# A change to a kernel

A Trainium2 kernel in raw Bass. Each change is traced through the code before it is run; then its result is given, and at the end why.

## The inputs

From the reference program:

~~~python
D_MODEL = 1024
BATCH = 1
SEQ = 128
DEPTH = 2
DEC_BATCH = 1
DEC_SEQ = 512
PAST_LEN = 128
GRID_W = 64
CONV_W = 256
CONV_K = 31
NA_HEADS = 4
NA_HEAD_DIM = 64
NA_W = NA_HEADS * NA_HEAD_DIM
NA_ROWS_MAX = 8
NA_COLS = 16
NA_QB = 16
NA_KB = NA_QB + NA_COLS
NA_CTX_QB = 128
DN_HEADS = 4
DN_DK = 128
DN_DV = 128
DN_QK_W = DN_HEADS * DN_DK
DN_V_W = DN_HEADS * DN_DV
DN_CONV_K = 5
DN_CHUNK = 64
ROPE_BASE = 10000.0
MIX_W = CONV_W + NA_W + DN_V_W
OFF_CONV = 0
OFF_NA = OFF_CONV + 2 * CONV_W
OFF_DN_QKV = OFF_NA + 3 * NA_W
OFF_DN_Z = OFF_DN_QKV + 2 * DN_QK_W + DN_V_W
OFF_DN_AB = OFF_DN_Z + DN_V_W
PROJ_W = OFF_DN_AB + 4 * DN_HEADS
N_GROUPS = 4
EXPERTS_PER_GROUP = 4
N_EXPERTS = N_GROUPS * EXPERTS_PER_GROUP
TOP_K = 2
D_EXPERT = 256
EPS = 1e-6
NEG_INF = -1e30
kernel_name = "hybrid_conv_natten_deltanet_hmoe_prefix_step"
~~~

The reference program's inputs, by name, type and shape:

~~~text
x_prompt: float32 [1, 128, 1024]
x_sample: float32 [1, 512, 1024]
cache_na_k: float32 [1, 2, 128, 4, 64]
cache_na_v: float32 [1, 2, 128, 4, 64]
state_delta: float32 [1, 2, 2, 4, 128, 128]
c: float32 [1, 1024]
c_ctx: float32 [1024]
w_mod: float32 [2, 1024, 6144]
b_mod: float32 [2, 6144]
g_norm1: float32 [2, 1024]
g_norm2: float32 [2, 1024]
w_in: float32 [2, 1024, 3344]
conv_a_w: float32 [2, 31, 256]
conv_a_b: float32 [2, 256]
ln_a_g: float32 [2, 256]
ln_a_b: float32 [2, 256]
na_rel_bias: float32 [2, 4, 15, 31]
dn_conv_w: float32 [2, 5, 1536]
dn_a_log: float32 [2, 2, 4]
dn_dt_bias: float32 [2, 2, 4]
dn_norm_g: float32 [2, 128]
w_out: float32 [2, 1024, 1024]
router_wg: float32 [2, 1024, 4]
router_bg: float32 [2, 4]
router_we: float32 [2, 1024, 16]
router_be: float32 [2, 16]
w1: float32 [2, 16, 1024, 256]
w3: float32 [2, 16, 1024, 256]
w2: float32 [2, 16, 256, 1024]
g_final: float32 [1024]
~~~

## The kernel

This version passes the check below. Parts that the changes do not touch are left out, as marked.

~~~python
from contextlib import ExitStack
import numpy as np
import concourse.bass as bass
from concourse import mybir
from concourse.alu_op_type import AluOpType as ALU
ACT = mybir.ActivationFunctionType
F32 = mybir.dt.float32
AX = mybir.AxisListType.X
P = 128
L = 2
D = 1024
KD = D // P
TS, TC = 512, 128
T = TS + TC
# ... lines 15 to 22 left out
NE, NG, EPG, FE = 16, 4, 4, 256
# ... lines 24 to 27 left out
CLEN = TS + CPAD + TC
DLEN = TS + DPAD + TC
DST = DLEN + 2
CU, SLEN = CLEN + 2 * CPAD, DLEN + 2 * DPAD
RO, CO = 15, 31
# ... lines 33 to 40 stand in the diff
R_LNG, R_LNB, R_DW, R_NG, R_GF = 128, 130, 132, 192, 193
NROW2 = 201 - 128
G_GLU, G_DN, G_Z, G_QK = 0, 4, 16, 20
G_ATT, G_CTX, G_OUT, G_MOE = 24, 40, 42, 50
G_ALL = G_MOE + KD
NPAIR = ((2 * T + NE * (P - 1)) // P + 1) // 2
NBLK = 2 * NPAIR
C_ID, C_PERM, C_ONE = 0, 128, 256
# ... lines 49 to 53 left out
C_IOTA = C_NEG + GRID
C_SC = C_IOTA + 4
# ... lines 56 to 62 stand in the diff
    c[:, C_ID:C_ID + P] = np.eye(P)
    c[i, C_PERM + (i ^ 32)] = 1.0
    c[:, C_ONE:C_ONE + P] = 1.0
    pos = np.arange(TS)
# ... lines 67 to 84 left out
    c[:, C_IOTA:C_IOTA + 4] = np.arange(4)
    c[:, C_SC] = EPS
    c[:, C_SC + 1] = -0.5 * np.log(DK)
    c[:, C_SC + 2] = 1.0
    c[:, C_THR:C_THR + NCH] = P * np.arange(NCH)
# ... lines 90 to 95 stand in the diff
        self.sem, self.per_layer, self.first = sem, per_layer, first
    def at(self, layer, n):
        return layer * self.per_layer + (n + self.first)
def build(nc, x_prompt, x_sample, cache_k, cache_v, state, c, c_ctx, w_mod, b_mod, g1, g2, w_in, conv_w,
          conv_b, ln_g, ln_b, rel_bias, dn_conv_w, a_log, dt_bias, norm_g, w_out, wg, bg, we, be, w1, w3, w2,
# ... lines 101 to 106 left out
    with ExitStack() as ctx:
        def sb(name, shape):
            return ctx.enter_context(nc.sbuf_tensor(name, shape, F32))
        def signal(name, per_layer, first=0):
            return Signal(ctx.enter_context(nc.semaphore(name)), per_layer, first)
        def heads(ap):
            return ap.rearrange("p (h n) -> p h n", h=4)
        ps = ctx.enter_context(nc.psum_tensor("ps", [P, 8 * 512], F32))
        ring = [sb(f"ring{i}", [P, SLOT]) for i in range(3)]
# ... lines 116 to 119 left out
        tok = sb("tok", [P, 2, NCH, DH * DK])
        zs = sb("zs", [P, DH, T])
        mixA = sb("mixA", [P, 2, CLEN])
        mixb_reg = sb("mixb_reg", [P, 2 * SLEN])
        mixB = mixb_reg[:, 0:2 * T].rearrange("p (t n) -> p t n", t=2)
# ... lines 125 to 131 stand in the diff
        prm = tmp_reg[:, 0:2 * P].rearrange("p (t n) -> p t n", t=2)
        cin_reg = sb("cin_reg", [P, 2 * CU])
        cin = cin_reg[:, :].rearrange("p (t n) -> p t n", t=2)
# ... lines 135 to 148 stand in the diff
        rbias = carve(20)
        wr = carve(KD * 20).rearrange("p (k n) -> p k n", k=KD)
        wab = carve(KD * 16).rearrange("p (k n) -> p k n", k=KD)
        st = carve(16)
        rt = small[:, at[0]:at[0] + 400]
# ... lines 154 to 163 left out
        def bank(b, n=512):
            return ps[:, 512 * b:512 * b + n]
        ident = cst[:, C_ID:C_ID + P]
# ... lines 167 to 199 left out
        blocks = ctx.enter_context(nc.sbuf_tensor("blocks", [P, NBLK + 1], mybir.dt.int32))
        zero = sb("zero", [P, P])
        xload = hreg[:, :].rearrange("p (c d) -> p c d", c=NCH)
        once = {n: ctx.enter_context(nc.semaphore(n)) for n in
# ... lines 204 to 212 stand in the diff
        bias_copied = signal("bias_copied", 16)
        bias_loaded = signal("bias_loaded", 32)
        kvc_loaded = signal("kvc_loaded", 32)
# ... lines 216 to 223 stand in the diff
        norm_ss = signal("norm_ss", 2)
        norm_r = signal("norm_r", 2)
# ... lines 226 to 231 left out
        v_done = signal("v_done", 1)
# ... lines 233 to 251 left out
        att_ptc = signal("att_ptc", 18)
        att_o = signal("att_o", 20)
        att_oc = signal("att_oc", 20)
# ... lines 255 to 311 left out
        xys_zeroed = ctx.enter_context(nc.semaphore("xys_zeroed"))
# ... lines 313 to 316 left out
        up_done = signal("up_done", NBLK, 2)
# ... lines 318 to 321 left out
        y_done = signal("y_done", NBLK, 2)
# ... lines 323 to 326 left out
        act_step = signal("act_step", ACT_STEPS)
# ... lines 328 to 331 left out
        def _(sp):
            sp.dma_start(cst[:, :], consts).then_inc(once["cst_loaded"], 16)
            sp.dma_start(xload[:, 0:4, :], x_sample[0].rearrange("(c p) d -> p c d", p=P)).then_inc(once["first_loaded"], 16)
            sp.dma_start(xload[:, 4, :], x_prompt[0]).then_inc(once["first_loaded"], 16)
            sp.dma_start(prm[0:8, 0, :], c[0].rearrange("(k p) -> k p", p=P)).then_inc(once["first_loaded"], 16)
            sp.dma_start(prm[8:16, 0, :], c_ctx.rearrange("(k p) -> k p", p=P)).then_inc(once["first_loaded"], 16)
            sp.wait_ge(once["pad_ready"], 1)
            for o in (0, GRID + NB):
                sp.dma_start(bias_pad.ap()[:, o:o + GRID], rst[0:GRID, 0:GRID]).then_inc(once["pads_written"], 16)
# ... lines 341 to 382 stand in the diff
                need(blocks_ready, 1)
                sp.sem_inc(once["sp_turns"], 1)
                e = sp.value_load(blocks[0:1, 1:2], min_val=0, max_val=NE - 1)
# ... lines 386 to 393 left out
                with sp.Fori(1, NPAIR) as pr:
                    with sp.If(pr * 2 < in_use):
                        for q in range(2):
                            e = sp.value_load(blocks[0:1, bass.ds(pr * 2 + q, 1)], min_val=0, max_val=NE - 1)
                            sp.wait_ge(up_done.sem, up_done.at(l, q - 1) + pr * 2)
                            up_load(q, e)
                            sp.wait_ge(xg_turned.sem, xg_turned.at(l, q) + pr * 2)
                            xg_load(1 - q, pr * 2 + q + 1)
                            sp.wait_ge(y_done.sem, y_done.at(l, q - 1) + pr * 2)
# ... lines 403 to 410 stand in the diff
                            sp.sem_inc(xg_loaded[q].sem, 16)
            sp.wait_ge(once["y_stored"], 32)
        @block.tensor
        def _(pe):
            mm = nc.tensor.matmul
            turn = nc.tensor.transpose
            pe.sem_inc(gemm_done.sem, 1)
            for s in (xg_turned, up_done, y_done):
                pe.sem_inc(s.sem, 2)
            pe.wait_ge(once["cst_loaded"], 16)
            pe.wait_ge(once["first_loaded"], 64)
            for k in range(KD):
                if k >= 2:
                    pe.wait_ge(once["x_turned"], k - 1)
# ... lines 425 to 427 left out
            turn(bank(4, 16), prm[0:16, 0, :], ident[0:16, 0:16]).then_inc(once["cond_turned"], 1)
            pe.wait_ge(once["x_turned"], KD)
            pe.wait_ge(once["cond_ready"], 1)
# ... lines 431 to 457 stand in the diff
                def norm_sums(n):
# ... lines 459 to 464 left out
                def gemm(g, lhs, rhs, nk=KD, before=None):
                    need(gemm_out[g % 2], g // 2)
                    o = gslot(g % 2)
                    for k in range(nk):
                        if before:
                            before(k)
                        mm(o[:, 0:TS], lhs(k), rhs(k)[:, 0:TS], start=k == 0, stop=k == nk - 1)
                        ins = mm(o[:, TS:T], lhs(k), rhs(k)[:, TS:T], start=k == 0, stop=k == nk - 1)
                    ins.then_inc(gemm_done.sem, 1)
# ... lines 474 to 482 stand in the diff
                                ins = mm(ps[:, 2048 + 256 * t:2304 + 256 * t], hT[:, k, t * P:(t + 1) * P], wt[:, k, :],
                                         start=k == 0, stop=k == KD - 1)
                        ins.then_inc(v_done.sem, 1)
                        continue
                    for m in range(4):
                        gemm(g, lambda k: wt[:, k, m * P:(m + 1) * P], lambda k: hT[:, k, :],
                             before=(lambda k: need(h_ready, k + 1)) if g == 0 else None)
# ... lines 490 to 519 left out
                def scores(i):
# ... lines 521 to 534 left out
                    ins.then_inc(gemm_done.sem, 1)
# ... lines 536 to 542 left out
                def values(i):
                    need(att_ptc, i + 1)
                    src = pT_[i % 2]
# ... lines 546 to 552 stand in the diff
                            for j in range(NCH):
                                va = vna[:, j, 64 * h:64 * h + 64] if j < 4 else kvc[1][:, 64 * h:64 * h + 64]
                                ins = mm(o, va, src[:, P * j:P * (j + 1)], start=j == 0, stop=j == NCH - 1)
                        else:
                            ins = mm(o, vna[:, 4, 64 * h:64 * h + 64], src[:, P * (h % 2):P * (h % 2 + 1)], start=True, stop=True)
                        ins.then_inc(att_o.sem, 1)
                need(kc_copied, 1)
                need(newk_copied, 1)
# ... lines 561 to 571 stand in the diff
                    mm(ps[:, a:a + TS], ones, tmp[:, t % 2, 0:TS], start=True, stop=True)
                    mm(ps[:, a + TS:a + T], ones, tmp[:, t % 2, TS + DPAD:DLEN], start=True, stop=True).then_inc(l2_ss.sem, 1)
                def rope(t):
# ... lines 575 to 577 left out
                    mm(bank(2 * (t % 2)), cst[:, C_PERM:C_PERM + P], dnT[:, t, 0:TS], start=True, stop=True)\
                        .then_inc(rope_mm.sem, 1)
                need(att_ptc, 18)
# ... lines 581 to 595 stand in the diff
                    if t < 2:
# ... lines 597 to 611 left out
                def cols(cc):
                    a = cc * P + (DPAD if cc == 4 else 0)
# ... lines 614 to 620 stand in the diff
                        for h in range(4):
                            gate = gsp[:, chunk(j, d), 4 * d + h:4 * d + h + 1]
                            ins = mm(bank(4 * d)[:, h * P:(h + 1) * P], gate.to_broadcast([P, P]), tri, start=True, stop=True)
# ... lines 624 to 705 left out
                def mix(k):
                    if k < 2:
                        return (mixA[:, k, 0:TS], mixA[:, k, TS + CPAD:CLEN])
                    if k < 4:
                        return (mixB[:, k - 2, 0:TS], mixB[:, k - 2, TS:T])
# ... lines 711 to 720 stand in the diff
                            need(mixc_ready, k - 3)
                        lhs = wt[:, k, (m % 4) * P:(m % 4 + 1) * P]
                        mm(gslot(gg % 2)[:, 0:TS], lhs, mix(k)[0], start=k == 0, stop=k == KD - 1)
                        ins = mm(gslot(gg % 2)[:, TS:T], lhs, mix(k)[1], start=k == 0, stop=k == KD - 1)
                    ins.then_inc(gemm_done.sem, 1)
# ... lines 726 to 732 left out
                pe.sem_inc(once["pe_turns"], 1)
# ... lines 734 to 759 left out
                def block(pr, q):
                    def at(n):
                        def wait(sig, base, step):
# ... lines 763 to 769 stand in the diff
                    ins.then_inc(up_done.sem, 1)
                    turn_block(1 - q, at(q))
                    here(hid_ready, q + 1, 2)
# ... lines 773 to 783 left out
                    ins.then_inc(y_done.sem, 1)
# ... lines 785 to 788 left out
                pe.sem_inc(once["pe_turns"], 1)
                in_use = pe.value_load(blocks[0:1, NBLK:NBLK + 1], min_val=1, max_val=NBLK)
                with pe.Fori(0, NPAIR) as pr:
# ... lines 792 to 794 left out
                    with pe.Else():
                        for sig, n in ((up_done, 0), (xg_turned, 1), (hid_turned, 0), (y_done, 0)):
                            pe.wait_ge(sig.sem, sig.at(l, n) + pr * 2)
                            pe.sem_inc(sig.sem, 2)
                need(comb_done, NCH)
                need(xg_copied, NBLK + 1)
                for k in range(KD):
# ... lines 802 to 804 left out
                    ins.then_inc(gemm_done.sem, 1)
# ... lines 806 to 810 left out
            for k in range(KD):
# ... lines 812 to 814 left out
                for t in range(NCH):
                    ins = turn(gslot(k % 2)[:, t * P:(t + 1) * P], xT[:, k, t * P:(t + 1) * P], ident)
                ins.then_inc(once["y_turned"], 1)
# ... lines 818 to 839 stand in the diff
                    (prm[R_G2:R_G2 + 8, 0, :], g2[l].rearrange("(r p) -> r p", p=P)),
# ... lines 841 to 854 left out
                ]
# ... lines 856 to 861 stand in the diff
                    for k in range(KD):
# ... lines 863 to 882 left out
                for t in range(2):
                    evac(G_GLU + t, dnT[:, 10 + t, 0:T], scale=0.5).then_inc(gemm_out[t].sem, 1)
                for t in range(2):
                    evac(G_GLU + 2 + t, zs[:, t, :], ACT.Tanh, 0.5).then_inc(gemm_out[t].sem, 1)
                def dn_silu_of(t):
# ... lines 888 to 890 left out
                    A_(dnT[:, t, 0:DLEN], tmp[:, t % 2, 0:DLEN], ACT.Silu).then_inc(dn_silu.sem, 1)
                need(pads_zeroed, 1)
                for t in range(12):
# ... lines 894 to 898 left out
                    A_(stage[t % 2][:, 2 * DPAD + TS:2 * DPAD + T], gslot(g % 2)[:, TS:T], ACT.Copy)\
                        .then_inc(gemm_out[g % 2].sem, 1)
# ... lines 901 to 903 left out
                for t in range(4):
                    evac(G_Z + t, zs[:, t, :], ACT.Silu).then_inc(gemm_out[t % 2].sem, 1)
# ... lines 906 to 908 left out
                A_(ab, ps[:, 3584:3664].rearrange("p (c n) -> p c n", c=NCH), ACT.Copy).then_inc(ab_copied.sem, 1)
# ... lines 910 to 912 left out
                for t in range(4):
                    evac(G_QK + t, qkT[:, t, :]).then_inc(gemm_out[t % 2].sem, 1)
                need(v_done, 1)
                A_(vna.rearrange("p t n -> p (t n)"), ps[:, 2048:2048 + NCH * NAW], ACT.Copy).then_inc(v_copied.sem, 1)
# ... lines 917 to 931 left out
                A_(kcT, ps[:, 2048:2048 + 256], ACT.Copy).then_inc(kc_copied.sem, 1)
                need(newk_turned, 1)
                A_(newk, ps[:, 2560:2560 + 256], ACT.Copy).then_inc(newk_copied.sem, 1)
# ... lines 935 to 941 left out
                for t in range(2):
                    need(ln_y, t + 1)
                    A_(mixA[:, t, :], mixA[:, t, :], ACT.Silu).then_inc(mixa_ready.sem, 1)
# ... lines 945 to 956 left out
                def att_copy(i):
# ... lines 958 to 961 left out
                    A_(pT_[i % 2][:, 0:n], ps[:, 2048:2048 + n], ACT.Copy).then_inc(att_ptc.sem, 1)
                def att_store(i):
                    for h in ([i % 4] if i < 16 else [2 * (i - 16), 2 * (i - 16) + 1]):
                        u = i if i < 16 else h + 16
# ... lines 966 to 972 stand in the diff
                        att_probs(i + 1)
                    att_copy(i)
# ... lines 975 to 980 stand in the diff
                            need(l2_ss, t - 1)
# ... lines 982 to 994 left out
                for t in range(8):
                    need(kv_turned, t + 1)
                    A_(tok[:, t // 4, :, P * (t % 4):P * (t % 4 + 1)],
                       ps[:, 2048 + 1024 * (t % 2):2048 + 1024 * (t % 2) + T].rearrange("p (c n) -> p c n", c=NCH),
                       ACT.Copy).then_inc(kv_copied.sem, 1)
# ... lines 1000 to 1003 left out
                for j in range(5):
# ... lines 1005 to 1016 left out
                    for n in range(1, LEV):
                        for d in range(2):
                            need(dn_w, 2 * (LEV - 1) * j + 2 * (n - 1) + d + 1)
                            A_(B[d]["W"], heads(bank(4 * d)), ACT.Copy).then_inc(dn_wc.sem, 1)
# ... lines 1021 to 1041 left out
                A_(lrow, ps[0:20, 3072:3072 + T], ACT.Copy).then_inc(logit_copied.sem, 1)
# ... lines 1043 to 1046 left out
                for c_ in range(NCH):
                    need(ht_turned, c_ + 1)
                    A_(htok[:, c_, :], ps[:, 1024 * (c_ % 2):1024 * (c_ % 2) + D], ACT.Copy).then_inc(ht_copied.sem, 1)
                def wait(pr, sig, base, step):
                    act.wait_ge(sig.sem, sig.at(l, base) + pr * step)
                def copy_tokens(pr, q):
                    wait(pr, xg_turned, q + 1, 2)
                    A_(xgT[q], ps[:, 0:D].rearrange("p (k n) -> p k n", k=KD), ACT.Copy).then_inc(xg_copied.sem, 1)
# ... lines 1055 to 1057 left out
                def block(pr, q):
                    wait(pr, up_done, q + 1, 2)
                    A_(sil, bank(2, FE), ACT.Silu).then_inc(sil_ready.sem, 1)
                    copy_tokens(pr + q, 1 - q)
                    wait(pr, hid_turned, q + 1, 2)
# ... lines 1063 to 1068 stand in the diff
                with act.Fori(0, NPAIR) as pr:
                    with act.If(pr * 2 < in_use):
                        block(pr, 0)
                        block(pr, 1)
                    with act.Else():
                        for sig, n in ((sil_ready, 0), (xg_copied, 1), (hid_copied, 0)):
                            wait(pr, sig, n, 2)
                            act.sem_inc(sig.sem, 2)
                        for q in range(2):
                            wait(pr, ys_stored[q], 0, 16)
                            act.sem_inc(ys_stored[q].sem, 16)
            assert n_step[0] == ACT_STEPS, n_step
            act.wait_ge(gemm_out[0].sem, gemm_out[0].at(L, 0))
            act.wait_ge(gemm_out[1].sem, gemm_out[1].at(L, 0))
# ... lines 1083 to 1097 left out
            act.wait_ge(newkv_stored.sem, 32 * L)
            act.wait_ge(state_stored.sem, 32 * L)
            act.wait_ge(once["y_stored"], 32)
        @block.vector
# ... lines 1102 to 1107 stand in the diff
                V.tensor_copy(xT[:, k, :], gslot(k % 2)).then_inc(once["x_turned"], 1)
            for s in gemm_out:
                dve.sem_inc(s.sem, 1)
            dve.sem_inc(y_out.sem, 2)
            for s in ys_stored:
                dve.sem_inc(s.sem, 16)
            dve.wait_ge(once["x_turned"], KD)
            dve.wait_ge(once["pads_written"], 32)
            for l in range(L):
                n_step = [0]
                def need(sig, n):
                    dve.wait_ge(sig.sem, sig.at(l, n))
                def count(ins):
                    n_step[0] += 1
                    ins.then_inc(dve_step.sem, 1)
                    return n_step[0]
                def step(ins):
                    need(dve_step, count(ins))
                need(gemm_done, 0)
# ... lines 1127 to 1146 stand in the diff
                def norm(n):
                    need(norm_r, n + 1)
# ... lines 1149 to 1152 left out
                for t in range(2):
# ... lines 1154 to 1156 left out
                    V.scalar_tensor_tensor(cin[:, t, 2 * CPAD + TS:2 * CPAD + T], zs[:, t, TS:T], 1.0,
                                           dnT[:, 10 + t, TS:T], ALU.add, ALU.mult).then_inc(conv_in.sem, 1)
                need(conv_in, 2)
                taps = [(k, t) for k in range(CK) for t in range(2)]
                last = [0, 0]
                def conv_tap():
# ... lines 1163 to 1166 left out
                    src = cin[:, t, k:k + CLEN]
# ... lines 1168 to 1172 left out
                for t in range(12):
# ... lines 1174 to 1177 left out
                    for k in range(DCK):
                        w = pT[:, R_DW + 12 * k + t:R_DW + 12 * k + t + 1]
                        src = stage[t % 2][:, k:k + DLEN]
# ... lines 1181 to 1198 left out
                V.tensor_tensor(gsp, ab[:, :, 0:8], row, ALU.add).then_inc(g_abs.sem, 1)
# ... lines 1200 to 1204 left out
                V.tensor_scalar(beta, beta, 0.5, 0.5, ALU.mult, ALU.add).then_inc(g_ready.sem, 1)
# ... lines 1206 to 1222 left out
                def att_scores(i):
# ... lines 1224 to 1228 left out
                    if i < 16:
# ... lines 1230 to 1232 left out
                        V.tensor_scalar(s[:, TS:T], o[:, TS:T], HD ** -0.5, None, ALU.mult).then_inc(gemm_out[gg % 2].sem, 1)
# ... lines 1234 to 1236 left out
                    else:
                        V.tensor_scalar(s[:, 0:P], o[:, 0:P], HD ** -0.5, None, ALU.mult)
                        V.tensor_scalar(s[:, P:2 * P], o[:, TS:T], HD ** -0.5, None, ALU.mult).then_inc(gemm_out[gg % 2].sem, 1)
# ... lines 1240 to 1243 left out
                def att_norm(i):
# ... lines 1245 to 1250 left out
                    else:
                        r = st[:, 12 + 2 * (i % 2):14 + 2 * (i % 2)]
                        step(V.reciprocal(r, r))
# ... lines 1254 to 1268 stand in the diff
                        V.tensor_tensor(dnT[:, t, TS + DPAD:DLEN], dnT[:, t, TS + DPAD:DLEN], rst[:, TS:T], ALU.mult)\
                            .then_inc(l2_x.sem, 1)
                    if t >= 1:
# ... lines 1272 to 1274 left out
                        if u:
# ... lines 1276 to 1286 stand in the diff
                V.tensor_tensor(ekd.rearrange("p (d c h) -> p d c h", d=2, c=NCH), tot,
# ... lines 1288 to 1305 left out
                for j in range(5):
# ... lines 1307 to 1320 left out
                    for d in range(2):
                        need(dn_c1, 2 * j + d + 1)
                        V.tensor_tensor(B[d]["X"], over_heads(ident), heads(bank(4 * d)), ALU.subtract)
                        V.tensor_tensor(B[d]["XT"], over_heads(ident), B[d]["Cs0"], ALU.subtract).then_inc(dn_x.sem, 1)
# ... lines 1325 to 1344 left out
                    for d in range(2):
# ... lines 1346 to 1355 left out
                        else:
                            need(dn_state, 2 * j + d)
                            V.tensor_tensor(out, out, heads(bank(4 * d + 3)), ALU.add).then_inc(dn_state.sem, 1)
# ... lines 1359 to 1373 left out
                def add_to_x(m, s, gain):
                    V.scalar_tensor_tensor(xT[:, m, 0:TS], gslot(s)[:, 0:TS], mod[:, gain + m, 0:1], xT[:, m, 0:TS],
                                           ALU.mult, ALU.add)
                    V.scalar_tensor_tensor(xT[:, m, TS:T], gslot(s)[:, TS:T], mod[:, gain + m, 1:2], xT[:, m, TS:T],
                                           ALU.mult, ALU.add).then_inc(gemm_out[s].sem, 1)
# ... lines 1379 to 1386 left out
                gates, lr, e4, mx, ci, mn = r(0, 16), r(80, 20), r(180, 4), rt[:, 200:205], r(205, 4), rt[:, 225:230]
# ... lines 1388 to 1418 left out
                V.tensor_tensor(rt[:, 0:80], oh[0], oh[1], ALU.add).then_inc(sel_ready.sem, 1)
# ... lines 1420 to 1456 left out
                def block(pr, q):
                    def wait(sig, base, step_):
                        dve.wait_ge(sig.sem, sig.at(l, base) + pr * step_)
# ... lines 1460 to 1499 left out
                def need(sig, n):
                    pool.wait_ge(sig.sem, sig.at(l, n))
# ... lines 1502 to 1566 left out
def kernel(**inputs):
# ... lines 1568 to 1571 left out
    for name in [*_INS, "constants"]:
# ... lines 1573 to 1575 left out
        args.append(nc.dram_tensor(f"in_{name}", a.shape, F32, kind="ExternalInput").ap())
    for name, shape in _OUTS:
        args.append(nc.dram_tensor(f"out_{name}", shape, F32, kind="ExternalOutput").ap())
# ... lines 1579 to 1583 left out
~~~

## The check

Each version is built for the chip and then run in the instruction-level simulator with its race detector on. The run must end, and the outputs must be finite and agree with the reference within bounds. A version can fail by a data race, a semaphore race, a deadlock, NaN or inf, wrong values, a read of memory that it has not written, or a refusal by the build. The simulator fills memory that was never written with NaN and refuses most reads of bytes that still belong to an earlier tile.

## Change 1, to the kernel above

~~~diff
--- before.py
+++ after.py
@@ -33,8 +33,29 @@
 LEV = 7
 IN_CHUNKS = [(0, 512), (1280, 512), (1792, 512), (2304, 512), (2816, 512), (512, 512), (1024, 256)]
 SLOT = KD * 512
-MOD_CHUNKS = [*range(4), *range(11, 19)]
-MOD_READ = {i: sum(j % 3 == i % 3 for j in MOD_CHUNKS if j <= i) for i in MOD_CHUNKS}
+NMOD, MOD_FIRST = 12, 4
+def mods_beside_attention(layer):
+    last = NMOD * (layer + 1) + (MOD_FIRST if layer + 1 < L else 0)
+    return list(range(NMOD * layer + MOD_FIRST, last))
+def ring_table():
+    slot, value, before, up_base = {}, {}, {}, []
+    count, held = [0, 0, 0], [None, None, None]
+    for layer in range(L):
+        items = [("in", layer, c) for c in range(7)]
+        items += [("mod", n) for n in mods_beside_attention(layer)] + [("out", layer, i) for i in range(2)]
+        if layer == 0:
+            items = [("mod", n) for n in range(MOD_FIRST)] + items
+        shift = (3 - len(items)) % 3
+        for i, item in enumerate(items):
+            s = (i + shift) % 3
+            count[s] += 16
+            slot[item], value[item], before[item] = s, count[s], held[s]
+            held[s] = item
+        up_base.append(list(count))
+        held = [("up", layer), ("up", layer), ("down", layer)]
+        for s in range(2):
+            count[s] += 32 * NPAIR
+    return slot, value, before, up_base
 PRM_DMAS = 17
 ACT_STEPS, DVE_STEPS, POOL_STEPS = 17, 222, 1
 R_BMOD, R_G1, R_G2, R_CW, R_CB = 0, 48, 56, 64, 126
@@ -56,7 +77,8 @@
 C_THR = C_SC + 4
 C_EXC = C_THR + NCH
 C_BLK = C_EXC + NE * NE
-NC = C_BLK + NBLK
+C_SEL = C_BLK + NBLK
+NC = C_SEL + 2
 def constants():
     c = np.zeros((P, NC), np.float32)
     i = np.arange(P)
@@ -90,6 +112,7 @@
     e = np.arange(NE)
     c[:, C_EXC:C_EXC + NE * NE] = (e[None, :] < e[:, None]).reshape(-1)
     c[:, C_BLK:C_BLK + NBLK] = np.arange(NBLK)
+    c[:, C_SEL:C_SEL + 2] = i[:, None] % 32 == np.arange(2)[None, :]
     return c
 class Signal:
     def __init__(self, sem, per_layer, first=0):
@@ -125,7 +148,7 @@
         stage = [mixb_reg[:, SLEN * i:SLEN * (i + 1)] for i in range(2)]
         cst = sb("cst", [P, NC])
         work = sb("work", [P, 6 * T])
-        small = sb("small", [P, 1110])
+        small = sb("small", [P, 1110 + 272])
         rst = sb("rst", [P, T])[:, :]
         tmp_reg = sb("tmp_reg", [P, 2 * CLEN])
         tmp = tmp_reg[:, :].rearrange("p (t n) -> p t n", t=2)
@@ -135,14 +158,16 @@
         S = [heads(cin_reg[:, 512 * d:512 * d + 512]) for d in range(2)]
         qkT = work[:, 0:4 * T].rearrange("p (t n) -> p t n", t=4)
         vna = work[:, 4 * T:4 * T + NCH * NAW].rearrange("p (t n) -> p t n", t=NCH)
-        mrow = [work[0:2, 512 * i:512 * i + 512] for i in range(4)]
+        first_rows = [work[:, 512 * i:512 * i + 512] for i in range(4)]
+        later_rows = [tmp_reg[:, 512 * i:512 * i + 512] for i in range(2)]
         lrow = work[0:20, 2048:2048 + T]
         at = [0]
         def carve(n):
             at[0] += n
             return small[:, at[0] - n:at[0]]
         pT = carve(201)
-        condT = carve(2 * KD)
+        condT = carve(32 * KD).rearrange("p (k m) -> p k m", k=KD)
+        mod_next = carve(8 * MOD_FIRST)
         mod = carve(96).rearrange("p (j c) -> p j c", c=2)
         A = [carve(2 * KD).rearrange("p (j c) -> p j c", c=2) for _ in range(2)]
         alog, dtb, ealog = carve(8), carve(8), carve(8)
@@ -204,9 +229,12 @@
                 ("first_loaded", "x_turned", "cond_ready", "pad_ready", "pads_written", "cst_loaded", "y_turned", "y_copied",
                  "y_stored", "pool_turns", "sp_turns", "pe_turns", "act_turns",
                  "dve_turns", "cond_turned", "fin_sq", "fin_ss", "fin_r", "fin_y", "pe_first")}
-        ring_loaded = [signal(f"ring_loaded{i}", 16 * 7 + 32 * n) for i, n in enumerate((NPAIR, NPAIR, 0))]
+        ring_loaded = [ctx.enter_context(nc.semaphore(f"ring_loaded{i}")) for i in range(3)]
+        slot_of, loaded_at, held_before, up_base = ring_table()
         w2_loaded = [signal(f"w2_loaded{i}", 16 * NPAIR) for i in range(2)]
-        mod_used = [signal(f"mod_used{i}", n) for i, n in enumerate((5, 3, 4))]
+        mod_used = ctx.enter_context(nc.semaphore("mod_used"))
+        mod_copied = ctx.enter_context(nc.semaphore("mod_copied"))
+        mod_turned = ctx.enter_context(nc.semaphore("mod_turned"))
         gemm_done = signal("gemm_done", G_ALL, 1)
         gemm_out = [signal(f"gemm_out{i}", G_ALL // 2, 1) for i in range(2)]
         prm_loaded = signal("prm_loaded", 16 * PRM_DMAS)
@@ -216,8 +244,6 @@
         state_loaded = signal("state_loaded", 32)
         prm_turned = signal("prm_turned", 1)
         pT_ready = signal("pT_ready", 1)
-        mod_copied = signal("mod_copied", 12)
-        mod_turned = signal("mod_turned", 12)
         mod_ready = signal("mod_ready", 1)
         mod2_ready = signal("mod2_ready", 1)
         sq_ready = signal("sq_ready", 2 * KD)
@@ -341,42 +367,50 @@
             for l in range(L):
                 def need(sig, n):
                     sp.wait_ge(sig.sem, sig.at(l, n))
-                for i in range(21):
-                    s = i % 3
-                    if i < 2:
-                        need(up_done, 0)
-                    elif i == 2:
-                        need(y_done, 0)
-                    elif i < 7:
-                        need(mod_used[s], MOD_READ[i - 3])
-                    elif i < 11:
-                        need(gemm_done, 4 * (i - 6))
-                    elif i < 13:
-                        need(gemm_done, G_Z + 4 * (i - 10))
-                    elif i == 13:
-                        need(v_done, 1)
-                    else:
-                        need(mod_used[s], MOD_READ[i - 3])
-                    if i < 4 or 11 <= i < 19:
-                        c_ = i if i < 4 else i - 7
-                        src, w = w_mod[l][:, 512 * c_:512 * c_ + 512], 512
-                    elif i < 11:
-                        o, w = IN_CHUNKS[i - 4]
+                def slot_free(item):
+                    if item is None:
+                        return
+                    if item[0] == "mod":
+                        sp.wait_ge(mod_used, item[1] + 1)
+                    elif item[0] == "in" and item[2] == 6:
+                        sp.wait_ge(v_done.sem, v_done.at(item[1], 1))
+                    elif item[0] == "in":
+                        sp.wait_ge(gemm_done.sem, gemm_done.at(item[1], 4 * (item[2] + 1)))
+                    elif item[0] == "up":
+                        sp.wait_ge(up_done.sem, up_done.at(item[1] + 1, 0))
+                    elif item[0] == "down":
+                        sp.wait_ge(y_done.sem, y_done.at(item[1] + 1, 0))
+                def ring_load(item):
+                    slot_free(held_before[item])
+                    w = 512
+                    if item[0] == "mod":
+                        src = w_mod[item[1] // NMOD][:, 512 * (item[1] % NMOD):512 * (item[1] % NMOD) + 512]
+                    elif item[0] == "in":
+                        o, w = IN_CHUNKS[item[2]]
                         src = w_in[l][:, o:o + w]
                     else:
-                        src, w = w_out[l][:, 512 * (i - 19):512 * (i - 18)], 512
-                    dst = ring[s][:, 0:KD * w].rearrange("p (k n) -> p k n", k=KD)
-                    sp.dma_start(dst, src.rearrange("(k p) n -> p k n", p=P)).then_inc(ring_loaded[s].sem, 16)
+                        src = w_out[l][:, 512 * item[2]:512 * item[2] + 512]
+                    dst = ring[slot_of[item]][:, 0:KD * w].rearrange("p (k n) -> p k n", k=KD)
+                    sp.dma_start(dst, src.rearrange("(k p) n -> p k n", p=P)).then_inc(ring_loaded[slot_of[item]], 16)
+                if l == 0:
+                    for n in range(MOD_FIRST):
+                        ring_load(("mod", n))
+                for c_ in range(7):
+                    ring_load(("in", l, c_))
+                for n in mods_beside_attention(l):
+                    ring_load(("mod", n))
+                for i in range(2):
+                    ring_load(("out", l, i))
                 def up_load(q, e):
                     dst = ring[q][:, :].rearrange("p (k m n) -> p m k n", k=KD, m=2)
                     for m, w in enumerate((w1, w3)):
-                        sp.dma_start(dst[:, m], w[l, e].rearrange("(k p) n -> p k n", p=P)).then_inc(ring_loaded[q].sem, 16)
+                        sp.dma_start(dst[:, m], w[l, e].rearrange("(k p) n -> p k n", p=P)).then_inc(ring_loaded[q], 16)
                 def down_load(q, e):
                     dst = ring[2][:, 2048 * q:2048 * q + 2048].rearrange("p (k n) -> p k n", k=FT)
                     sp.dma_start(dst, w2[l, e].rearrange("(k p) n -> p k n", p=P)).then_inc(w2_loaded[q].sem, 16)
                 def xg_load(q, b):
                     sp.dma_start(xg[q], xs[bass.ds(b * P, P), :]).then_inc(xg_loaded[q].sem, 16)
-                need(mod_used[0], MOD_READ[18])
+                slot_free(("mod", mods_beside_attention(l)[-1]))
                 up_load(0, 0)
                 need(gemm_done, G_OUT + 8)
                 down_load(0, 0)
@@ -403,8 +437,8 @@
                             down_load(q, e)
                     with sp.Else():
                         for q in range(2):
-                            sp.wait_ge(ring_loaded[q].sem, ring_loaded[q].at(l, 16 * 7) + pr * 32)
-                            sp.sem_inc(ring_loaded[q].sem, 32)
+                            sp.wait_ge(ring_loaded[q], up_base[l][q] + pr * 32)
+                            sp.sem_inc(ring_loaded[q], 32)
                             sp.wait_ge(w2_loaded[q].sem, w2_loaded[q].at(l, 0) + pr * 16)
                             sp.sem_inc(w2_loaded[q].sem, 16)
                             sp.wait_ge(xg_loaded[q].sem, xg_loaded[q].at(l, 16 * (1 - q)) + pr * 16)
@@ -431,27 +465,29 @@
             for l in range(L):
                 def need(sig, n):
                     pe.wait_ge(sig.sem, sig.at(l, n))
-                ct = condT.rearrange("p (c k) -> p c k", c=2)
-                def mod_rows(m, bnk):
-                    i = MOD_CHUNKS[m]
-                    need(ring_loaded[i % 3], 16 * (i // 3 + 1))
-                    w = ring[i % 3][:, 0:4096].rearrange("p (k n) -> p k n", k=KD)
+                def loaded(item):
+                    pe.wait_ge(ring_loaded[slot_of[item]], loaded_at[item])
+                    return ring[slot_of[item]]
+                def mod_rows(n, bnk):
+                    w = loaded(("mod", n))[:, 0:4096].rearrange("p (k n) -> p k n", k=KD)
                     for k in range(KD):
-                        ins = mm(bank(bnk)[0:2], ct[:, :, k], w[:, k, :], start=k == 0, stop=k == KD - 1)
-                    ins.then_inc(mod_used[i % 3].sem, 1)
-                def mod_turn(m, at_):
-                    need(mod_copied, m + 1)
-                    pe.sem_inc(once["pe_turns"], 1)
+                        j = k % 4
+                        ins = mm(bank(bnk)[32 * j:32 * j + 32], condT[:, k, :], w[:, k, :], start=k < 4, stop=k >= 4)
+                    ins.then_inc(mod_used, 1)
+                def mod_turn(n, rows_, at_):
+                    pe.wait_ge(mod_copied, n + 1)
                     for j in range(4):
-                        ins = turn(ps[:, at_ + 2 * j:at_ + 2 * j + 2], mrow[m % 4][:, P * j:P * (j + 1)], ident[0:2, 0:2])
-                    ins.then_inc(mod_turned.sem, 1)
-                for m in range(4):
-                    if m >= 2:
-                        need(mod_copied, m - 1)
-                    mod_rows(m, 4 + m % 2)
-                    if m:
-                        mod_turn(m - 1, 3072 + 8 * (m - 1))
-                mod_turn(3, 3072 + 24)
+                        ins = mm(ps[:, at_ + 2 * j:at_ + 2 * j + 2], rows_[:, P * j:P * (j + 1)], cst[:, C_SEL:C_SEL + 2],
+                                 start=True, stop=True)
+                    ins.then_inc(mod_turned, 1)
+                if l == 0:
+                    for n in range(MOD_FIRST):
+                        if n >= 2:
+                            pe.wait_ge(mod_copied, n - 1)
+                        mod_rows(n, 4 + n % 2)
+                        if n:
+                            mod_turn(n - 1, first_rows[n - 1], 3072 + 8 * (n - 1))
+                    mod_turn(3, first_rows[3], 3072 + 24)
                 need(prm_loaded, 16 * PRM_DMAS)
                 turn(bank(7, P), prm[:, 0, :], ident)
                 turn(ps[:, 3584 + P:3584 + P + NROW2], prm[0:NROW2, 1, :], ident[0:NROW2, 0:NROW2]).then_inc(prm_turned.sem, 1)
@@ -474,9 +510,7 @@
                 norm_sums(0)
                 g = 0
                 for ci, (o, w) in enumerate(IN_CHUNKS):
-                    s = (4 + ci) % 3
-                    need(ring_loaded[s], 16 * ((4 + ci) // 3 + 1))
-                    wt = ring[s][:, 0:KD * w].rearrange("p (k n) -> p k n", k=KD)
+                    wt = loaded(("in", l, ci))[:, 0:KD * w].rearrange("p (k n) -> p k n", k=KD)
                     if w == 256:
                         for t in range(NCH):
                             for k in range(KD):
@@ -546,7 +580,7 @@
                     for h in ([i % 4] if i < 16 else [2 * (i - 16), 2 * (i - 16) + 1]):
                         u = i if i < 16 else h + 16
                         r = slice(64 * (h % 2), 64 * (h % 2) + 64)
-                        o = ps[r, 512 * (6 + u % 2):512 * (6 + u % 2) + P]
+                        o = ps[r, 3072:3072 + P]
                         if u >= 2:
                             need(att_oc, u - 1)
                         if i < 16:
@@ -561,11 +595,16 @@
                 need(ln_r, 1)
                 scores(0)
                 scores(1)
+                beside = mods_beside_attention(l)
                 for i in range(18):
                     turn_probs(i)
                     if i + 2 < 18:
                         scores(i + 2)
                     values(i)
+                    if 2 <= i < 2 + len(beside):
+                        mod_turn(beside[i - 2], later_rows[i % 2], 2688 + 8 * (i - 2))
+                    if 1 <= i < 1 + len(beside):
+                        mod_rows(beside[i - 1], 7)
                 def l2_sums(t):
                     need(l2_sq, t + 1)
                     a = 2048 + 1024 * (t % 2)
@@ -581,15 +620,12 @@
                 need(att_oc, 20)
                 need(gemm_out[0], (G_CTX + 2) // 2)
                 need(gemm_out[1], (G_CTX + 2) // 2)
+                need(mod2_ready, 1)
                 for t in range(9):
                     if t < 8:
                         l2_sums(t)
                     if t >= 1:
                         rope(t - 1)
-                    if t >= 1:
-                        mod_turn(3 + t, 1536 + 8 * (t - 1))
-                    if t < 8:
-                        mod_rows(4 + t, 1)
                 for t in range(8):
                     if t < 4:
                         need(rope_x, 4 + t + 1)
@@ -614,7 +650,6 @@
                     return slice(a, a + P)
                 need(kv_copied, 8)
                 need(gc_exp, 1)
-                need(mod2_ready, 1)
                 def decay_rows(j):
                     for d in range(2):
                         tri = cst[:, (C_UP, C_LO)[d]:(C_UP, C_LO)[d] + P]
@@ -711,10 +746,8 @@
                     return (dnT[:, 4 + k, 0:TS], dnT[:, 4 + k, TS + DPAD:DLEN])
                 for m in range(KD):
                     gg = G_OUT + m
-                    s = (19 + m // 4) % 3
                     if m % 4 == 0:
-                        need(ring_loaded[s], 16 * ((19 + m // 4) // 3 + 1))
-                    wt = ring[s][:, 0:4096].rearrange("p (k n) -> p k n", k=KD)
+                        wt = loaded(("out", l, m // 4))[:, 0:4096].rearrange("p (k n) -> p k n", k=KD)
                     need(gemm_out[gg % 2], gg // 2)
                     for k in range(KD):
                         if m == 0 and k >= 4:
@@ -763,7 +796,7 @@
                             pe.wait_ge(sig.sem, sig.at(l, base) + (pr + n) * step)
                         return wait
                     here = at(0)
-                    here(ring_loaded[q], 16 * 7 + 32, 32)
+                    pe.wait_ge(ring_loaded[q], up_base[l][q] + 32 + pr * 32)
                     here(xg_copied, q + 1, 2)
                     for k in range(KD):
                         ins = mm(bank(2), xgT[q][:, k, :], ring[q][:, 512 * k:512 * k + 512], start=k == 0, stop=k == KD - 1)
@@ -818,22 +851,7 @@
         @block.scalar
         def _(act):
             A_ = nc.scalar.activation
-            act.wait_ge(once["cst_loaded"], 16)
-            act.wait_ge(once["cond_turned"], 1)
-            A_(condT, bank(4, 16), ACT.Silu).then_inc(once["cond_ready"], 1)
-            act.wait_ge(once["cond_ready"], 1)
-            act.wait_ge(once["x_turned"], KD)
-            act.wait_ge(once["pads_written"], 32)
-            for l in range(L):
-                n_step = [0]
-                def need(sig, n):
-                    act.wait_ge(sig.sem, sig.at(l, n))
-                def step(ins):
-                    n_step[0] += 1
-                    ins.then_inc(act_step.sem, 1)
-                    need(act_step, n_step[0])
-                need(gemm_out[0], 0)
-                need(gemm_out[1], 0)
+            def load_params(l):
                 loads = [
                     (prm[R_BMOD:R_BMOD + 48, 0, :], b_mod[l].rearrange("(r p) -> r p", p=P)),
                     (prm[R_G1:R_G1 + 8, 0, :], g1[l].rearrange("(r p) -> r p", p=P)),
@@ -856,6 +874,25 @@
                 assert len(loads) == PRM_DMAS
                 for dst, src in loads:
                     act.dma_start(dst, src).then_inc(prm_loaded.sem, 16)
+            act.wait_ge(once["cst_loaded"], 16)
+            act.wait_ge(once["cond_turned"], 1)
+            act.wait_ge(once["pad_ready"], 1)
+            A_(condT[:, :, 0:2], bank(4, 16).rearrange("p (c k) -> p k c", c=2), ACT.Silu).then_inc(once["cond_ready"], 1)
+            act.wait_ge(once["cond_ready"], 1)
+            act.wait_ge(once["x_turned"], KD)
+            act.wait_ge(once["pads_written"], 32)
+            for l in range(L):
+                n_step = [0]
+                def need(sig, n):
+                    act.wait_ge(sig.sem, sig.at(l, n))
+                def step(ins):
+                    n_step[0] += 1
+                    ins.then_inc(act_step.sem, 1)
+                    need(act_step, n_step[0])
+                need(gemm_out[0], 0)
+                need(gemm_out[1], 0)
+                if l == 0:
+                    load_params(0)
                 act.dma_start(bias_pad.ap()[:, GRID:GRID + NB],
                               rel_bias[l].rearrange("(a n) -> a n", a=1).to_broadcast([GRID, NB])).then_inc(bias_copied.sem, 16)
                 def norm(n):
@@ -966,7 +1003,7 @@
                         need(att_o, u + 1)
                         r = slice(64 * (h % 2), 64 * (h % 2) + 64)
                         t = slice((i // 4) * P, (i // 4 + 1) * P) if i < 16 else slice(TS, T)
-                        A_(mixB[r, h // 2, t], ps[r, 512 * (6 + u % 2):512 * (6 + u % 2) + P], ACT.Copy).then_inc(att_oc.sem, 1)
+                        A_(mixB[r, h // 2, t], ps[r, 3072:3072 + P], ACT.Copy).then_inc(att_oc.sem, 1)
                 att_probs(0)
                 for i in range(18):
                     if i + 1 < 18:
@@ -975,6 +1012,7 @@
                     if i >= 1:
                         att_store(i - 1)
                 att_store(17)
+                act.wait_ge(mod_turned, mods_beside_attention(l)[-1] + 1)
                 for t in range(9):
                     if t < 8:
                         if t >= 2:
@@ -1063,6 +1101,8 @@
                     A_(hidT, bank(3, FE), ACT.Copy).then_inc(hid_copied.sem, 1)
                     store(pr, q)
                 copy_tokens(0, 0)
+                if l + 1 < L:
+                    load_params(l + 1)
                 need(blocks_ready, 1)
                 act.sem_inc(once["act_turns"], 1)
                 in_use = act.value_load(blocks[0:1, NBLK:NBLK + 1], min_val=1, max_val=NBLK)
@@ -1102,6 +1142,7 @@
         def _(dve):
             V = nc.vector
             V.memset(zero[:, :], 0.0)
+            V.memset(condT[:, :, :], 0.0)
             V.memset(rst[:, 0:GRID], 0.0).then_inc(once["pad_ready"], 1)
             for k in range(KD):
                 dve.wait_ge(once["pe_first"], k + 1)
@@ -1127,20 +1168,20 @@
                 for s in stage:
                     V.memset(s, 0.0)
                 V.memset(cin_reg[:, :], 0.0).then_inc(pads_zeroed.sem, 1)
-                def mod_copy(m, bnk):
-                    i = MOD_CHUNKS[m]
-                    need(mod_used[i % 3], MOD_READ[i])
-                    if m >= 4:
-                        need(mod_turned, m - 3)
-                    V.tensor_copy(mrow[m % 4], bank(bnk)[0:2]).then_inc(mod_copied.sem, 1)
-                for m in range(4):
-                    mod_copy(m, 4 + m % 2)
+                def mod_copy(n, bnk, rows_):
+                    dve.wait_ge(mod_used, n + 1)
+                    V.tensor_copy(rows_, bank(bnk)).then_inc(mod_copied, 1)
+                if l == 0:
+                    for n in range(MOD_FIRST):
+                        mod_copy(n, 4 + n % 2, first_rows[n])
                 need(prm_turned, 1)
                 V.tensor_copy(pT, ps[:, 3584:3584 + 201]).then_inc(pT_ready.sem, 1)
                 need(pT_ready, 1)
-                need(mod_turned, 4)
+                if l == 0:
+                    dve.wait_ge(mod_turned, MOD_FIRST)
                 both = pT.rearrange("p (r a) -> p r a", a=1)
-                step(V.tensor_tensor(mod[:, 0:16, :], ps[:, 3072:3104].rearrange("p (j c) -> p j c", c=2),
+                first = ps[:, 3072:3104] if l == 0 else mod_next
+                step(V.tensor_tensor(mod[:, 0:16, :], first.rearrange("p (j c) -> p j c", c=2),
                                      both[:, 0:16].to_broadcast([P, 16, 2]), ALU.add))
                 V.scalar_tensor_tensor(A[0], mod[:, 8:16, :], 1.0, both[:, R_G1:R_G1 + KD].to_broadcast([P, KD, 2]),
                                        ALU.add, ALU.mult).then_inc(mod_ready.sem, 1)
@@ -1254,15 +1295,26 @@
                         for j in range(2):
                             ins = V.tensor_scalar(s[:, P * j:P * (j + 1)], s[:, P * j:P * (j + 1)], r[:, j:j + 1], None, ALU.mult)
                         ins.then_inc(att_n.sem, 1)
+                beside = mods_beside_attention(l)
                 att_scores(0)
                 for i in range(18):
                     if i + 1 < 18:
                         att_scores(i + 1)
                     att_norm(i)
+                    if 2 <= i < 2 + len(beside):
+                        if i >= 4:
+                            dve.wait_ge(mod_turned, beside[i - 4] + 1)
+                        mod_copy(beside[i - 2], 7, later_rows[i % 2])
+                    if i == 3 + len(beside):
+                        dve.wait_ge(mod_turned, beside[-1] + 1)
+                        if l + 1 < L:
+                            V.tensor_copy(mod_next, ps[:, 2752:2784])
+                        step(V.tensor_tensor(mod[:, 16:48, :], ps[:, 2688:2752].rearrange("p (j c) -> p j c", c=2),
+                                             both[:, 16:48].to_broadcast([P, 32, 2]), ALU.add))
+                        V.scalar_tensor_tensor(A[1], mod[:, 32:40, :], 1.0, both[:, R_G2:R_G2 + KD].to_broadcast([P, KD, 2]),
+                                               ALU.add, ALU.mult).then_inc(mod2_ready.sem, 1)
                 need(newkv_stored, 32)
                 for t in range(9):
-                    if t >= 1:
-                        mod_copy(3 + t, 1)
                     if t < 8:
                         need(l2_r, t + 1)
                         V.tensor_tensor(dnT[:, t, 0:TS], dnT[:, t, 0:TS], rst[:, 0:TS], ALU.mult)
@@ -1276,11 +1328,6 @@
                             need(rope_x, u)
                         step(V.tensor_tensor(rsin, bank(2 * (u % 2)), cst[:, C_SIN:C_SIN + TS], ALU.mult))
                         V.tensor_tensor(dnT[:, u, 0:TS], rcos[u % 2], rsin, ALU.add).then_inc(rope_x.sem, 1)
-                need(mod_turned, 12)
-                step(V.tensor_tensor(mod[:, 16:48, :], ps[:, 1536:1600].rearrange("p (j c) -> p j c", c=2),
-                                     both[:, 16:48].to_broadcast([P, 32, 2]), ALU.add))
-                V.scalar_tensor_tensor(A[1], mod[:, 32:40, :], 1.0, both[:, R_G2:R_G2 + KD].to_broadcast([P, KD, 2]),
-                                       ALU.add, ALU.mult).then_inc(mod2_ready.sem, 1)
                 need(gc_done, 1)
                 step(V.tensor_copy(gcum, ps[:, 0:80]))
                 tot = gcum[:, 40:80].rearrange("p (c d h) -> p d c h", c=NCH, d=2)
~~~

### Trace

1. The hunks, in order.
- `ring_table`, `mods_beside_attention` replace `MOD_CHUNKS`, `MOD_READ`.
- `C_SEL`: two selector columns, `i % 32 == c`.
- `small` grows by 272; `first_rows` in `work`, `later_rows` in `tmp_reg`; `condT` becomes [128, 8, 32]; `mod_next` is new.
- `ring_loaded`, `mod_used`, `mod_copied`, `mod_turned` become plain semaphores.
- SP: `slot_free`, `ring_load`; new wait before `up_load(0, 0)`; `Else` uses `up_base`.
- PE: `mod_rows` writes four quadrants; `mod_turn` is a matmul; values output fixed at `3072:3200`; mod work moves into the attention loop (bank 7, `2688+`); `need(mod2_ready, 1)` moves up.
- ACT: `load_params` split out and issued early; strided `condT` write; wait on `mod_turned`.
- DVE: `condT` memset; `mod_copy`, `mod_next`, `mod[:, 16:48]` move into attention.

2. Ring table. Layer 0 has 4+7+12+2 = 25 items; shift (3−25)%3 = 2, so item i takes slot (i+2)%3. Mods 4..15 are items 11..22. Mod 13 takes slot 1, mod 14 slot 2, mod 15 slot 0, out 0 slot 1, out 1 slot 2. Counts: slot 2 has 9 items, slots 0 and 1 have 8, so `up_base[0]` = [128, 128, 144]. Layer 1 has 7+8+2 = 17 items; shift 1; mods 16..23, mod 23 in slot 0, outs in slots 1 and 2. Its first three loads land in slots 1, 2, 0 and wait for up, down, up of the layer before. `slot_free` has no "out" branch; is an out item ever a predecessor? No: the outs are the last two items, in different slots, and `held` is then overwritten.

3. Slot release. For "in" c the wait is `gemm_done.at(l, 4(c+1))`. Old constants: c = 0..3 gave 4..16; c = 4 gave G_Z+4 = 20; c = 5 gave 24. They agree; c = 6 uses `v_done`. `up_load(0, 0)` writes slot 0, whose last item is mod `beside[-1]`, and the wait is `mod_used >= 16` (24 in layer 1). `down_load(0, 0)` follows `need(gemm_done, G_OUT + 8)`, which also frees slot 1. Each up pair adds 32 to slots 0 and 1, matching `32 * NPAIR` and `up_base + 32 + pr * 32`.

4. `mod_rows` flags. k = 0..3 start a group in quadrants 0..3; k = 4..7 accumulate. The Trainium skill, PSUM — Partial Sum Buffer, states that groups in different quadrants of one bank are independent. Partition 32j+c holds the sum of k = j and j+4; `mod_turn` with `C_SEL` adds the four into [128, 2]. Columns 2..31 of `condT` are zeros from the memset, which DVE issues before the instruction that raises `pad_ready`; ACT waits `pad_ready` before its Silu write. All 128 partitions of the bank are written, so the full-bank `mod_copy` reads nothing unwritten. `small` grows by 240+32 = 272, as allocated.

5. Attention loop, counts. PE trip i: `values(i)`, `mod_turn(beside[i-2])`, `mod_rows(beside[i-1], 7)`. Trip 1: `mod_rows(4)`, `mod_used` = 5. DVE trip 2: `mod_copy(4)` waits 5, writes `later_rows[0]`, `mod_copied` = 5. PE trip 2: `mod_turn(4)` waits 5, reads `later_rows[0]`, then `mod_rows(5)` overwrites bank 7 behind that wait. DVE trip 4 overwrites `later_rows[0]` after `mod_turned >= 5`. Last: rows at trip 12, turn at trip 13 into 2776:2784. Does `att_norm(2)` need PE beyond trip 2? It needs `scores(2)`, issued in trip 0; `att_scores(3)` needs `scores(3)`, issued in trip 1. No cycle forms. Mods 12..15 go to 2752:2784, which DVE copies into `mod_next` at trip 15; the bias is added in layer 1 from the new `pT`.

6. Values output. Before, `o` alternated between banks 6 and 7 with `u % 2`, and `if u >= 2: need(att_oc, u - 1)` waited for the copy of u−2, the same buffer. Now every u writes bank 6, partitions `r`. u and u−2 share `r` (h%2 alternates; for u = 16..19, h = 0..3), so the byte overwrite is still covered. But u = 1 writes partitions 64:128 of bank 6 with no wait on `att_oc`, while ACT's `att_store(0)` reads partitions 0:64. Is that a collision? Per the same PSUM page, different quadrants of one bank may be used at once. Further, `values(1)` needs `att_ptc >= 2`, from `att_copy(1)`, and `att_store(0)` comes right after it on ACT, so the two do overlap in time, in quadrants 0–1 against 2–3. That is legal on the chip.

7. Bank 5 (2560:3072). `mod_turn` writes 2688..2784 on all 128 partitions. `att_copy(i)` reads `ps[:, 2048:2048 + n]`. `values` consumes `src[:, P*j:P*(j+1)]` for j < NCH = 5, so for i < 16 the copy spans 640 columns, 2048:2688, and 2560:2688 lies in bank 5. The bytes are disjoint; the bank and quadrants are shared. Is the PE write ordered against that read? PE trip i: `values(i)` waits `att_ptc >= i+1`, so copy i is complete before `mod_turn`. `att_copy(i+1)` must follow `turn_probs(i+1)`, which PE issues after `mod_turn`; the Trainium skill, TensorE: Matmul & The Clock Gate, states that matmuls complete in program order. The wait inside `att_copy` is left out. PE against ACT is thus separated.

8. DVE's new reads of bank 5. At i = 3+12 = 15, after `att_norm(15)` and `mod_turned >= 16`, DVE runs `tensor_copy(mod_next, ps[:, 2752:2784])` and the `tensor_tensor` on `ps[:, 2688:2752]`. `att_norm(15)` raises `att_n`, the signal for the probabilities of trip 15. PE's `turn_probs(15)` then fills 2048:2688, 2560:2688 included, and ACT's `att_copy(15)` reads it. DVE's two reads wait only for `mod_turned`, raised at PE trip 13. PE waits for `mod2_ready` only after the loop. No printed line separates these DVE reads from the PE write or the ACT read of bank 5 on the same quadrants. Layer 1 repeats this at i = 11. The PSUM page counts any two engines on one bank and quadrant as a collision, disjoint columns and read against read included. The body of `turn_probs` is left out, but the region follows from `att_copy`'s operand.

9. `tmp_reg`. ACT waits `mod_turned` before the l2 loop rewrites `tmp`. Earlier users of `tmp` and of bank 7 (`ab` at 3584:3664) precede attention; their waits are left out. PE's `need(ln_r, 1)` precedes the loop.

10. Early `load_params(l + 1)` writes `prm` in `tmp_reg`, after `copy_tokens(0, 0)`, plus destinations that are left out. `later_rows` readers are long finished. Whether the MoE phase uses those bytes is not printed. `A[1]` and `mod[:, 16:48]` are written earlier than before, but after the previous layer's reads.

11. Weighing. Counts and values trace correctly; no deadlock appears. Step 8 leaves an unordered access pair in bank 5, first at layer 0, trip 15, present on every schedule as a missing order. Step 6's shared bank 6 is separated only by quadrant, and step 10 is possible but unseen. The forecast is a data race by PSUM bank conflict in bank 5.

Verdict before the run: it fails with a data race (chance of passing: 36 in 100).

### Result

The version failed with a data race.

~~~text
PsumBankConflict: PSUM bank conflict (core 0): DVE READ(ps) and the earlier Activation READ(ps) both use PSUM bank 5, partitions 0-31, and nothing orders them: the earlier instruction is Activation instruction #160 and engine DVE is only synchronized with Activation instructions through #159.
Prior Instruction I-6639 : ACT Activation wait:S[att_o]>=13 out=[dt.float32@hreg_set+1280:[[5120, 128], [1, 640]]] in=[dt.float32@ps_set+2048:[[4096, 128], [1, 640]], 0, 1, 0] func=ActivationFunctionType.Copy  update:S[att_ptc]++1
Current Instruction I-8441 : DVE TensorCopy wait:S[mod_turned]>=16 out=[dt.float32@small_set+457:[[1382, 128], [1, 32]]] in=[dt.float32@ps_set+2752:[[4096, 128], [1, 32]]] 
~~~

## Trying a fix

Step 8 found this: I-8441 is the `mod_next` copy behind `mod_turned` 16. I-6639 is an `att_copy`, likely trip 14's rather than step 8's trip 15. A repair must order both DVE reads against every `att_copy`; after the loop, `att_ptc` 18 does so.

~~~diff
--- before.py
+++ after.py
@@ -1306,12 +1306,12 @@
                             dve.wait_ge(mod_turned, beside[i - 4] + 1)
                         mod_copy(beside[i - 2], 7, later_rows[i % 2])
-                    if i == 3 + len(beside):
-                        dve.wait_ge(mod_turned, beside[-1] + 1)
-                        if l + 1 < L:
-                            V.tensor_copy(mod_next, ps[:, 2752:2784])
-                        step(V.tensor_tensor(mod[:, 16:48, :], ps[:, 2688:2752].rearrange("p (j c) -> p j c", c=2),
-                                             both[:, 16:48].to_broadcast([P, 32, 2]), ALU.add))
-                        V.scalar_tensor_tensor(A[1], mod[:, 32:40, :], 1.0, both[:, R_G2:R_G2 + KD].to_broadcast([P, KD, 2]),
-                                               ALU.add, ALU.mult).then_inc(mod2_ready.sem, 1)
+                dve.wait_ge(mod_turned, beside[-1] + 1)
+                need(att_ptc, 18)
+                if l + 1 < L:
+                    V.tensor_copy(mod_next, ps[:, 2752:2784])
+                step(V.tensor_tensor(mod[:, 16:48, :], ps[:, 2688:2752].rearrange("p (j c) -> p j c", c=2),
+                                     both[:, 16:48].to_broadcast([P, 32, 2]), ALU.add))
+                V.scalar_tensor_tensor(A[1], mod[:, 32:40, :], 1.0, both[:, R_G2:R_G2 + KD].to_broadcast([P, KD, 2]),
+                                       ALU.add, ALU.mult).then_inc(mod2_ready.sem, 1)
                 need(newkv_stored, 32)
                 for t in range(9):
~~~

With `att_ptc` at 18 all copies, and the turns that they read, are finished in both layers. PE enters `l2_sums` only after `mod2_ready`, so no later write meets the reads. The eighteenth copy needs no DVE work beyond the loop, so no cycle forms, and the step count stays. What remains is a hidden second fault, chiefly the early `load_params` of step 10, whose neighbours are not printed; passing is likelier than not. Chance of passing: 77 in 100.

The patched version passed the check.

The run confirms that `need(att_ptc, 18)` after the loop orders the DVE reads; it was not run on a chip. The patch cures the fault. That a copy follows the turns that it reads rests on the left-out body of `att_copy`. "every `att_copy`" is too broad: for i >= 16, `src[:, P * (h % 2):P * (h % 2 + 1)]` uses 256 columns, so those copies likely stay in bank 4, and a count of 16 would likely do. Overlap with the last trips is given up. The block placed before `att_norm(i)`, behind `need(att_ptc, i)`, likely serves too.

## Why change 1 failed

The Trainium skill, PSUM — Partial Sum Buffer, states that two engines on one bank and quadrant at once raise an error and that colliding readers mostly get wrong data, so on a chip the results can be wrong when the two overlap (not run). Before the change, DVE read `ps[:, 1536:1600]`, bank 3, after the attention loop and behind `need(mod_turned, 12)`. In PE's loop of `l2_sums` and `rope` only `mod_turn` wrote bank 3; `rope` and `mod_rows` wrote banks 0 to 2 and `l2_sums` banks 4 to 7.

The trace in hindsight. The forecast was right. Step 8 decided it: it named the DVE copy, its single wait and an ACT read of the same bank. It took the ACT read to be that of trip 15; the reported one is likely one trip earlier, unordered for the same reason, which step 8 missed. Step 7's 640-column span is confirmed by the message. Steps 7 and 8 rested in part on the left-out bodies of `att_copy` and `turn_probs`; steps 9 and 10 also rested on left-out lines. The patched version keeps bank 6 shared by quadrant (step 6), `mod_turn` into bank 5 (step 7) and the early `load_params` (step 10), and it passed with all three.

To carry over. When a small PSUM result is moved into spare columns during a busy loop, compute its bank and list every other engine's access to that bank, reads included. Each such pair on shared quadrants must be ordered by semaphore waits, directly or through a chain of them, even on disjoint columns.
